# A change to a kernel

A Trainium2 kernel in Tile. Each change is traced through the code before it is run; then its result is given, and at the end why.

## The inputs

From the reference program:

~~~python
D_MODEL = 1024
BATCH = 1
SEQ = 512
DEPTH = 2
DEC_BATCH = 8
DEC_SEQ = 8
PAST_LEN = 2048
PAGE_SIZE = 128
N_EVEN = (DEPTH + 1) // 2
N_ODD = DEPTH // 2
CONV_A_DIM = D_MODEL // 2
CONV_A_WIDTH = 31
HEAD_DIM = 64
N_Q_HEADS = (D_MODEL // 2) // HEAD_DIM
N_KV_HEADS = N_Q_HEADS // 4
WINDOW = 128
ROPE_DIM = HEAD_DIM // 4
ROPE_THETA = 500000.0
IN_EVEN = 2 * CONV_A_DIM + (N_Q_HEADS + 2 * N_KV_HEADS) * HEAD_DIM
OUT_EVEN_IN = CONV_A_DIM + N_Q_HEADS * HEAD_DIM
D_INNER = 2 * D_MODEL
SSM_HEAD_DIM = 64
SSM_HEADS = D_INNER // SSM_HEAD_DIM
SSM_STATE = 128
SSM_GROUPS = 4
SSM_CONV_WIDTH = 4
SSM_CONV_DIM = D_INNER + 2 * SSM_GROUPS * SSM_STATE
IN_ODD = D_INNER + SSM_CONV_DIM + SSM_HEADS
SSD_CHUNK = 128
D_FF = ((8 * D_MODEL // 3 + 255) // 256) * 256
FFN_CONV_WIDTH = 3
EPS = 1e-6
kernel_name = "hybrid_conformer_swa_mamba2_convffn_step"
~~~

The reference program's inputs, by name, type and shape:

~~~text
x_prompt: float32 [1, 512, 1024]
x_sample: float32 [8, 8, 1024]
state_conv_a: float32 [1, 8, 30, 512]
cache_win_k: float32 [1, 8, 128, 2, 64]
cache_win_v: float32 [1, 8, 128, 2, 64]
state_conv_c: float32 [1, 8, 3, 3072]
state_ssm: float32 [1, 8, 32, 64, 128]
state_ffn_conv: float32 [2, 8, 2, 2816]
norm_mix_e: float32 [1, 1024]
w_in_e: float32 [1, 1024, 1792]
conv_a_w: float32 [1, 31, 512]
conv_a_b: float32 [1, 512]
ln_a_g: float32 [1, 512]
ln_a_b: float32 [1, 512]
q_norm_g: float32 [1, 64]
k_norm_g: float32 [1, 64]
sinks: float32 [1, 8]
w_out_e: float32 [1, 1024, 1024]
norm_mix_o: float32 [1, 1024]
w_in_o: float32 [1, 1024, 5152]
conv_c_w: float32 [1, 4, 3072]
conv_c_b: float32 [1, 3072]
dt_bias: float32 [1, 32]
a_log: float32 [1, 32]
d_skip: float32 [1, 32]
gnorm_c: float32 [1, 2048]
w_out_o: float32 [1, 2048, 1024]
norm_ffn: float32 [2, 1024]
w_gate: float32 [2, 1024, 2816]
w_up: float32 [2, 1024, 2816]
ffn_conv_w: float32 [2, 3, 2816]
ffn_conv_b: float32 [2, 2816]
w_down: float32 [2, 2816, 1024]
~~~

## The kernel

This version passes the check below. Parts that the changes do not touch are left out, as marked.

~~~python
import numpy as np
import concourse.bass as bass
import concourse.tile as tile
from concourse import mybir
F32 = mybir.dt.float32
F32R = mybir.dt.float32r
AF = mybir.ActivationFunctionType
ALU = mybir.AluOpType
ADD, SUB, MUL, MAX, MIN = ALU.add, ALU.subtract, ALU.mult, ALU.max, ALU.min
P = 128
NP = 512
T = 576
HB = 288
DM = 1024
NF = 22
EPS = 1e-6
NEG = -1.0e30
HALF = (slice(0, HB), slice(HB, T))
PARTS = ((0, 8), (8, 15), (15, 22))
PV, _n = {}, 0
for _name, _w in (
    ("norm_e", 8), ("norm_o", 8), ("norm_f0", 8), ("norm_f1", 8),
    ("ca_w", 4 * 31), ("ca_b", 4), ("ln_g", 4), ("ln_b", 4), ("q_g", 1), ("k_g", 1),
    ("fw0", NF * 3), ("fb0", NF), ("fw1", NF * 3), ("fb1", NF),
    ("cc_w", 24 * 4), ("cc_b", 24), ("dsk", 16), ("gn", 16),
    ("sink_p", 8), ("sink_s", 2), ("dtb", 32), ("alog", 32),
):
    PV[_name] = _n
    _n += _w
NPV = _n
CV, _n = {}, 0
for _name, _w in (
    ("ident", 128), ("prot", 128), ("blk64", 128), ("blk2", 2), ("tri", 128), ("amask", 256),
    ("smask", 2 * 192), ("tris", 64), ("bmat", 64), ("bsel", 8), ("selx", 256), ("selm", 128),
):
    CV[_name] = _n
    _n += _w
NCV = _n
class Builder:
    NSLOT = 56
    def __init__(self, nc, tc, d, stack):
        self.nc, self.tc, self.d = nc, tc, d
        self.const = stack.enter_context(tc.tile_pool(name="const", bufs=1))
        self.xp = stack.enter_context(tc.tile_pool(name="xp", bufs=1))
        self.wp = stack.enter_context(tc.tile_pool(name="wp", bufs=1))
        self.sp = stack.enter_context(tc.tile_pool(name="sp", bufs=1))
        self.mp = stack.enter_context(tc.tile_pool(name="mp", bufs=1))
        self.pp = stack.enter_context(tc.tile_pool(name="pp", bufs=1, space=bass.MemoryType.PSUM))
        self.dp = stack.enter_context(tc.tile_pool(name="dp", bufs=1, space=bass.MemoryType.DRAM))
        self.idle = list(range(self.NSLOT))
        self.used = {}
    def S(self, name, n=T, dt=F32, rows=P):
        i = self.idle.pop(0)
        t = self.sp.tile([rows, n], dt, tag=f"s{i}", bufs=1, name=name)
        self.used[id(t)] = (i, t)
        return t
    def free(self, *tiles):
        for t in tiles:
            if isinstance(t, (list, tuple)):
                self.free(*t)
            else:
                self.idle.append(self.used.pop(id(t))[0])
    def Z(self, name, n, rows=P, bufs=2):
        return self.mp.tile([rows, n], F32, tag=name, bufs=bufs, name=name)
    def ps(self, name="ps"):
        return self.pp.tile([P, 512], F32, tag="aux", bufs=4, name=name)
    def pm(self):
        return self.pp.tile([P, 512], F32, tag="mm", bufs=4, name="mm")
    def pv(self, name, i=0, n=1):
        o = PV[name] + i
        return self.par[:, o:o + n]
    def cv(self, name, i=0, n=None, rows=P):
        o = CV[name] + i
        return self.cst[0:rows, o:o + n]
    def setup(self):
        nc, d = self.nc, self.d
        self.par = self.const.tile([P, NPV], F32, name="par")
        nc.scalar.dma_start(self.par, d["par"])
        self.x = []
        for k in range(8):
            t = self.xp.tile([P, T], F32, tag=f"x{k}", bufs=1, name=f"x{k}")
            (nc.scalar if k % 2 else nc.sync).dma_start(t, d["x"][k])
            self.x.append(t)
        self.cst = self.const.tile([P, NCV], F32, name="cst")
        nc.scalar.dma_start(self.cst, d["cst"])
        self.o1024 = self.const.tile([P, P], F32, name="o1024")
        nc.gpsimd.memset(self.o1024, 1.0 / DM)
        self.o512 = self.const.tile([P, P], F32, name="o512")
        nc.gpsimd.memset(self.o512, 1.0 / 512)
        self.ones = self.const.tile([P, P], F32, name="ones")
        nc.gpsimd.memset(self.ones, 1.0)
        self.eps = self.const.tile([P, 1], F32, name="eps")
        nc.gpsimd.memset(self.eps, EPS)
        self.ident = self.cv("ident", 0, 128)
    def weights(self, src, n):
        nc = self.nc
        raw = self.wp.tile([P, 1024], F32, tag="wr", bufs=3, name="wr")
        nc.sync.dma_start(raw[:, :n], src)
        hi = self.wp.tile([P, 1024], F32R, tag="wh", bufs=3, name="wh")
        lo = self.wp.tile([P, 1024], F32R, tag="wl", bufs=3, name="wl")
        nc.scalar.activation(hi[:, :n], raw[:, :n], AF.Copy)
        nc.vector.tensor_tensor(lo[:, :n], raw[:, :n], hi[:, :n].bitcast(F32), op=SUB)
        return hi, lo
    def mm3(self, out, w, blocks, xs, sl, m=P):
        nc = self.nc
        hi, lo = w
        n = len(blocks)
        for i, (b, (xh, xl)) in enumerate(zip(blocks, xs)):
            ws = slice(b * m, (b + 1) * m)
            nc.tensor.matmul(out, hi[:, ws], xh[:, sl], start=i == 0, stop=False)
            nc.tensor.matmul(out, hi[:, ws], xl[:, sl], start=False, stop=False)
            nc.tensor.matmul(out, lo[:, ws], xh[:, sl], start=False, stop=i == n - 1)
    def pair(self, name):
        return self.S(name + "h", T, F32R), self.S(name + "l", T, F32R)
    def split(self, src, out, sl=slice(0, T)):
        nc = self.nc
        h, l = out
        nc.scalar.activation(h[:, sl], src, AF.Copy)
        nc.vector.tensor_tensor(l[:, sl], src, h[:, sl].bitcast(F32), op=SUB)
    def rstd(self, out, mean_ps, sl):
        nc = self.nc
        nc.scalar.activation(out[:, sl], mean_ps, AF.Sqrt, bias=self.eps)
        nc.vector.reciprocal(out[:, sl], out[:, sl])
    def sq_add(self, acc, src, first, sl):
        nc = self.nc
        if first:
            nc.scalar.activation(acc[:, sl], src, AF.Square)
        else:
            t = self.S("sq")
            nc.scalar.activation(t[:, sl], src, AF.Square)
            nc.vector.tensor_tensor(acc[:, sl], acc[:, sl], t[:, sl], op=ADD)
            self.free(t)
    def norm_begin(self, gname, early):
        self.gname, self.early = gname, early
        self.ssq, self.rs = self.S("ssq"), self.S("rs")
        self.h = [self.pair("h") for _ in range(8)]
    def norm_tile(self, m, sl):
        nc = self.nc
        x = self.x[m][:, sl]
        if self.early:
            g = self.pv(self.gname, m)
            h, l = self.h[m]
            nc.scalar.activation(h[:, sl], x, AF.Copy, scale=g)
            nc.vector.scalar_tensor_tensor(l[:, sl], x, g, h[:, sl].bitcast(F32), op0=MUL, op1=SUB)
        self.sq_add(self.ssq, x, m == 0, sl)
    def norm_half(self, half):
        nc = self.nc
        sl = HALF[half]
        pm = self.ps("pm")
        nc.tensor.matmul(pm[:, :HB], self.o1024, self.ssq[:, sl], start=True, stop=True)
        self.rstd(self.rs, pm[:, :HB], sl)
        if not self.early:
            for k in range(8):
                t = self.S("hf")
                nc.vector.scalar_tensor_tensor(t[:, sl], self.x[k][:, sl], self.pv(self.gname, k), self.rs[:, sl],
                                               op0=MUL, op1=MUL)
                self.split(t[:, sl], self.h[k], sl)
                self.free(t)
        if half == 1:
            self.free(self.ssq)
    def norm_end(self):
        self.free(self.rs, self.h)
    def units(self, todo, lead):
        for u0 in (0,) + tuple(range(lead, len(todo))):
            grp = todo[:lead] if u0 == 0 else todo[u0:u0 + 1]
            ws = [self.weights(src, 8 * m) for src, m, _ in grp]
            for half in (0, 1):
                for w, (src, m, evac) in zip(ws, grp):
                    p = self.pm()
                    self.mm3(p[:m, :HB], w, range(8), self.h, HALF[half], m)
                    evac(half, p)
    def add_x(self, m, half, p):
        nc = self.nc
        sl = HALF[half]
        nc.vector.tensor_tensor(self.x[m][:, sl], self.x[m][:, sl], p[:, :HB], op=ADD)
    def out_proj(self, srcs, xs, kper, norm=False, last_y=False):
        mper = 8 // len(srcs)
        ws = {}
        tail = (3 if mper == 1 else 4) if norm else 0
        order = [(m, hf) for m in range(8 - tail) for hf in (0, 1)]
        order += [(m, hf) for hf in (0, 1) for m in range(8 - tail, 8)]
        for m, hf in order:
            c = m // mper
            if c not in ws:
                ws[c] = self.weights(srcs[c], mper * kper * P)
            p = self.pm()
            self.mm3(p[:, :HB], ws[c], [(m % mper) * kper + k for k in range(kper)], xs, HALF[hf])
            self.add_x(m, hf, p)
            if norm:
                self.norm_tile(m, HALF[hf])
                if m == 7:
                    self.norm_half(hf)
            if last_y and hf == 1:
                self.nc.sync.dma_start(self.d["y"][m], self.x[m])
    def ffn(self, l, next_norm):
# ... lines 196 to 198 left out
        po = self.Z("fpo", NF * 2, bufs=1)
        sl_of, y_of = {}, {}
        gbuf = {}
        rs = self.rs
        bt = lambda ap: ap.rearrange("p (b t) -> p b t", t=8)
        def gate_evac(f):
            def go(half, p):
                if half == 0:
                    g = gbuf[f] = self.S("gbuf", 594)
                    gs = g[:, 514:594].rearrange("p (b c) -> p b c", c=10)
                    nc.gpsimd.memset(g[:, 0:2], 0.0)
                    nc.gpsimd.tensor_copy(gs[:, :, 0:2], hist[:, f * 16:f * 16 + 16].rearrange("p (b c) -> p b c", c=2))
                    nc.vector.tensor_tensor(g[:, 2:290], p[:, :HB], rs[:, :HB], op=MUL)
                    return
                g = gbuf.pop(f)
                gs = g[:, 514:594].rearrange("p (b c) -> p b c", c=10)
                nc.vector.tensor_tensor(g[:, 290:514], p[:, 0:224], rs[:, HB:NP], op=MUL)
                nc.vector.tensor_tensor(gs[:, :, 2:10], bt(p[:, 224:288]), bt(rs[:, NP:]), op=MUL)
                nc.gpsimd.tensor_copy(so[:, f * 16:f * 16 + 16].rearrange("p (b c) -> p b c", c=2), gs[:, :, 8:10])
                nc.gpsimd.tensor_copy(po[:, f * 2:f * 2 + 2], g[:, 512:514])
                cv = self.S("gconv", 594)
                w = lambda k: self.pv(f"fw{l}", f * 3 + k)
                nc.vector.tensor_scalar(cv[:, :592], g[:, 0:592], w(0), None, op0=MUL)
                for k in (1, 2):
                    nc.vector.scalar_tensor_tensor(cv[:, :592], g[:, k:592 + k], w(k), cv[:, :592], op0=MUL, op1=ADD)
                sl = sl_of[f] = self.S("gsilu")
                b = self.pv(f"fb{l}", f)
                nc.scalar.activation(sl[:, :NP], cv[:, :NP], AF.Silu, bias=b)
                nc.scalar.activation(bt(sl[:, NP:]), cv[:, 514:594].rearrange("p (b c) -> p b c", c=10)[:, :, 0:8],
                                     AF.Silu, bias=b)
                nc.vector.tensor_tensor(sl, sl, rs, op=MUL)
                self.free(g, cv)
            return go
        def up_evac(f):
            def go(half, p):
                sl = sl_of[f]
                nc.vector.tensor_tensor(sl[:, HALF[half]], p[:, :HB], sl[:, HALF[half]], op=MUL)
                if half == 1:
                    y_of[f] = self.pair("y")
                    self.split(sl, y_of[f])
                    self.free(sl_of.pop(f))
            return go
        G = lambda f: (d["w_gate"][l, f], P, gate_evac(f))
        U = lambda f: (d["w_up"][l, f], P, up_evac(f))
        lead = 3
        self.units([G(f) for f in range(lead)], lead)
        for a, b in PARTS:
            for f in range(a, b):
                self.units([U(f)] + ([G(f + lead)] if f + lead < NF else []), 1)
            last = b == NF
            if last:
                nc.sync.dma_start(d["ffn_s"][l], so)
                nc.sync.dma_start(d["ffn_p"][l], po)
                self.free(so, hist)
                self.norm_end()
                if next_norm:
                    self.norm_begin(*next_norm)
            self.out_proj([d["w_down"][l, m][:, a * P:b * P] for m in range(8)], [y_of[f] for f in range(a, b)],
                          b - a, last and next_norm is not None, last and next_norm is None)
            self.free([y_of.pop(f) for f in range(a, b)])
    def mix0(self):
        nc, d = self.nc, self.d
        self.norm_begin("norm_e", True)
        for k in range(8):
            self.norm_tile(k, slice(0, T))
        for half in (0, 1):
            self.norm_half(half)
        rs = self.rs
        cos, sin = self.S("cos"), self.S("sin")
        cas = [self.S("cas", 608) for _ in range(2)]
        cas_v = [cas[i // 2][:, (i % 2) * 304:(i % 2) * 304 + 304].rearrange("p (b c) -> p b c", c=38) for i in range(4)]
        for i in range(4):
            nc.gpsimd.dma_start(cas_v[i][:, :, 0:30], d["ca_hist"][i])
        nc.scalar.dma_start(cos, d["cos"])
        nc.scalar.dma_start(sin, d["sin"])
        cap = [self.S("cap", 542) for _ in range(4)]
        ca = [self.S("ca") for _ in range(4)]
        sg = {}
        bt = lambda ap: ap.rearrange("p (b t) -> p b t", t=8)
        def a_gate(i):
            def go(half, p):
                if half == 0:
                    sg[i] = self.S("sg")
                    nc.gpsimd.memset(cap[i][:, 0:30], 0.0)
                sl = HALF[half]
                s = sg[i][:, sl]
                nc.vector.tensor_tensor(s, p[:, :HB], rs[:, sl], op=MUL)
                nc.scalar.activation(s, s, AF.Sigmoid)
                nc.vector.tensor_tensor(s, s, rs[:, sl], op=MUL)
            return go
        def a_val(i):
            def go(half, p):
                s = sg[i]
                if half == 0:
                    nc.vector.tensor_tensor(cap[i][:, 30:318], p[:, :HB], s[:, :HB], op=MUL)
                else:
                    nc.vector.tensor_tensor(cap[i][:, 318:542], p[:, :224], s[:, HB:NP], op=MUL)
                    nc.vector.tensor_tensor(cas_v[i][:, :, 30:38], bt(p[:, 224:288]), bt(s[:, NP:]), op=MUL)
                    nc.gpsimd.dma_start(d["ca_p"][i], cap[i][:, 512:542])
                    nc.gpsimd.dma_start(d["ca_s"][i], cas_v[i][:, :, 8:38])
                    self.free(sg.pop(i))
            return go
        pq, pk = (self.Z(n_, P, bufs=1) for n_ in ("pq", "pk"))
        nc.vector.tensor_scalar(pq, self.cv("prot", 0, P), self.pv("q_g"), None, op0=MUL)
        nc.vector.tensor_scalar(pk, self.cv("prot", 0, P), self.pv("k_g"), None, op0=MUL)
        def rope(src, g, prot, dst_p, dst_s):
            t2 = self.S("rt2")
            nc.vector.scalar_tensor_tensor(t2, src, g, cos, op0=MUL, op1=MUL)
            t1 = self.S("rt1")
            for half in (0, 1):
                pr = self.ps("pr")
                nc.tensor.matmul(pr[:, :HB], prot, src[:, HALF[half]], start=True, stop=True)
                nc.vector.tensor_tensor(t1[:, HALF[half]], pr[:, :HB], sin[:, HALF[half]], op=MUL)
            nc.vector.tensor_tensor(dst_p, t2[:, :NP], t1[:, :NP], op=ADD)
            nc.vector.tensor_tensor(dst_s, bt(t2[:, NP:]), bt(t1[:, NP:]), op=ADD)
            self.free(t2, t1)
        rsq = self.Z("rsq", 36, bufs=1)
        qg = {}
        qf = [self.S("qf", NP) for _ in range(4)]
        qss = self.S("qss", NP)
        qs, sqs = qss[:, 0:256], qss[:, 256:512]
        qs_v, sqs_v = (a.rearrange("p (b j t) -> p b j t", j=4, t=8) for a in (qs, sqs))
        def q_evac(j):
            def go(half, p):
                if half == 0:
                    qg[j] = self.S("qg")
                sl = HALF[half]
                nc.vector.tensor_tensor(qg[j][:, sl], p[:, :HB], rs[:, sl], op=MUL)
                if half == 0:
                    return
                qsq = self.S("qsq", NP)
                nc.scalar.activation(qsq, qg[j][:, :NP], AF.Square)
                nc.scalar.activation(sqs_v[:, :, j, :], bt(qg[j][:, NP:]), AF.Square)
                rq = self.ps("rq")
                for c in range(4):
                    nc.tensor.matmul(rq[:, 2 * c:2 * c + 2], qsq[:, c * P:(c + 1) * P], self.cv("blk2", 0, 2),
                                     start=True, stop=True)
                rv = rsq[:, 0:32].rearrange("p (c k j) -> p c k j", k=2, j=4)
                nc.vector.tensor_copy(rv[:, :, :, j], rq[:, 0:8].rearrange("p (c k) -> p c k", k=2))
                rope(qg[j], self.pv("q_g"), pq, qf[j], qs_v[:, :, j, :])
                self.free(qg.pop(j), qsq)
            return go
        kf, vf = self.S("kf"), self.S("vf")
        kg, ksq, krs = self.S("kg"), self.S("ksq"), self.S("krs")
        def k_evac(half, p):
            sl = HALF[half]
            nc.vector.tensor_tensor(kg[:, sl], p[:, :HB], rs[:, sl], op=MUL)
            nc.scalar.activation(ksq[:, sl], kg[:, sl], AF.Square)
            pm = self.ps("pm")
            nc.tensor.matmul(pm[:, :HB], self.cv("blk64", 0, P), ksq[:, sl], start=True, stop=True)
            self.rstd(krs, pm[:, :HB], sl)
            if half == 1:
                rope(kg, self.pv("k_g"), pk, kf[:, :NP], bt(kf[:, NP:]))
                nc.vector.tensor_tensor(kf, kf, krs, op=MUL)
                nc.gpsimd.dma_start(d["wk_p"], kf[:, NP - P:NP])
                nc.gpsimd.dma_start(d["wk_s"], kf[:, NP:])
        vt, vts = self.S("vt", NP), self.Z("vts", P, bufs=1)
        def v_evac(half, p):
            sl = HALF[half]
            nc.vector.tensor_tensor(vf[:, sl], p[:, :HB], rs[:, sl], op=MUL)
            if half == 1:
                nc.gpsimd.dma_start(d["wv_p"], vf[:, NP - P:NP])
                nc.gpsimd.dma_start(d["wv_s"], vf[:, NP:])
                pt = self.ps("pt")
                for c in range(4):
                    nc.tensor.transpose(pt[:, c * P:(c + 1) * P], vf[:, c * P:(c + 1) * P], self.ident)
                nc.scalar.activation(vt, pt, AF.Copy)
                pt = self.ps("pt")
                nc.tensor.transpose(pt[0:64, 0:P], vf[:, NP:], self.ident)
                nc.scalar.activation(vts[0:64, :], pt[0:64, 0:P], AF.Copy)
        todo = []
        for i in range(4):
            todo += [(d["w_in_e"][4 + i], P, a_gate(i)), (d["w_in_e"][i], P, a_val(i))]
        todo += [(d["w_in_e"][12], P, k_evac), (d["w_in_e"][13], P, v_evac)]
        todo += [(d["w_in_e"][8 + j], P, q_evac(j)) for j in range(4)]
        self.units(todo, 2)
        self.free(kg, ksq, krs, vf, cos, sin)
        self.norm_end()
        rq = self.ps("rq")
        for bh in range(2):
            nc.tensor.matmul(rq[:, 2 * bh:2 * bh + 2], sqs[:, bh * P:(bh + 1) * P], self.cv("blk2", 0, 2),
                             start=True, stop=True)
        nc.vector.tensor_copy(rsq[:, 32:36], rq[:, 0:4])
        nc.scalar.activation(rsq, rsq, AF.Sqrt, bias=self.eps)
        nc.vector.reciprocal(rsq, rsq)
        nc.vector.tensor_scalar(rsq, rsq, 0.125, None, op0=MUL)
        nsink = self.Z("nsink", 10, bufs=1)
        nc.vector.tensor_scalar(nsink[:, 0:8], self.pv("sink_p", 0, 8), -1.0, None, op0=MUL)
        nc.vector.tensor_scalar(nsink[:, 8:10], self.pv("sink_s", 0, 2), -1.0, None, op0=MUL)
        oh = [self.pair("o") for _ in range(4)]
        def softmax(scores, masks, scl, sinks, nsinks, width):
            n = len(scores)
            mx, den = self.Z("mx", 4, bufs=4), self.Z("den", 4, bufs=4)
            neg, es = self.Z("neg", 4, bufs=4), self.Z("es", 4, bufs=4)
            sm = []
            for i, s in enumerate(scores):
                t = self.S("sm", width)
                nc.vector.tensor_tensor_reduce(t, s, masks, 1.0, -3.0e38, op0=ADD, op1=MAX, accum_out=mx[:, i:i + 1])
                sm.append(t)
            nc.vector.scalar_tensor_tensor(neg[:, :n], mx[:, :n], -1.0, scl, op0=MUL, op1=MUL)
            nc.vector.tensor_tensor(neg[:, :n], neg[:, :n], nsinks, op=MIN)
            nc.vector.tensor_tensor(es[:, :n], neg[:, :n], sinks, op=ADD)
            nc.scalar.activation(es[:, :n], es[:, :n], AF.Exp)
            for i, t in enumerate(sm):
                nc.scalar.activation(t, t, AF.Exp, bias=neg[:, i:i + 1], scale=scl[:, i:i + 1], accum_out=den[:, i:i + 1])
            nc.vector.tensor_tensor(den[:, :n], den[:, :n], es[:, :n], op=ADD)
            nc.vector.reciprocal(den[:, :n], den[:, :n])
            for i, t in enumerate(sm):
                nc.scalar.activation(t, t, AF.Copy, scale=den[:, i:i + 1])
            return sm
        for n in range(4):
            po = self.ps("po")
            for kv in range(2):
                rows = slice(kv * 64, kv * 64 + 64)
                k0 = max(n - 1, 0) * P
                width = (n + 1) * P - k0
                scores = []
                for j in range(4):
                    if j % 2 == 0:
                        p = self.ps("sc")
                    o = p[:, (j % 2) * width:(j % 2 + 1) * width]
                    nc.tensor.matmul(o, qf[j][rows, n * P:(n + 1) * P], kf[rows, k0:k0 + width], start=True, stop=True)
                    scores.append(o)
                c0 = n * 8 + kv * 4
                pr = softmax(scores, self.cv("amask", 256 - width, width), rsq[:, c0:c0 + 4],
                             self.pv("sink_p", kv * 4, 4), nsink[:, kv * 4:kv * 4 + 4], width)
                nch = width // P
                for c in range(nch):
                    pt = self.ps("pt")
                    for j in range(4):
                        nc.tensor.transpose(pt[:, j * P:(j + 1) * P], pr[j][:, c * P:(c + 1) * P], self.ident)
                    ptb = self.S("ptb", NP)
                    nc.scalar.activation(ptb, pt, AF.Copy)
                    ch = k0 // P + c
                    nc.tensor.matmul(po[rows, :], vt[:, ch * P + kv * 64:ch * P + kv * 64 + 64], ptb,
                                     start=c == 0, stop=c == nch - 1)
                    self.free(ptb)
                self.free(pr)
            for j in range(4):
                self.split(po[:, j * P:(j + 1) * P], oh[j], slice(n * P, (n + 1) * P))
        kct = [self.S("kct", 512) for _ in range(2)]
        vc = [self.S("vc", 512) for _ in range(2)]
        for i in range(2):
            nc.sync.dma_start(kct[i], d["kct"][i])
            nc.sync.dma_start(vc[i], d["vc"][i])
        po = self.ps("po")
        for bh in range(2):
            for kv in range(2):
                rows = slice(kv * 64, kv * 64 + 64)
                p = self.ps("sc")
                for b4 in range(4):
                    b = bh * 4 + b4
                    nc.tensor.matmul(p[b4 * 32:b4 * 32 + 32, 0:P], qs[rows, b * 32:b * 32 + 32],
                                     kct[bh][rows, b4 * P:(b4 + 1) * P], start=True, stop=True)
                nc.tensor.matmul(p[:, P:192], qs[rows, bh * P:(bh + 1) * P], kf[rows, NP:], start=True, stop=True)
                c0 = 32 + bh * 2 + kv
                pr, = softmax([p[:, 0:192]], self.cv("smask", bh * 192, 192), rsq[:, c0:c0 + 1],
                              self.pv("sink_s", kv), nsink[:, 8 + kv:9 + kv], 192)
                pt = self.ps("pt")
                nc.tensor.transpose(pt[:, 0:P], pr[:, 0:P], self.ident)
                nc.tensor.transpose(pt[0:64, P:2 * P], pr[:, P:192], self.ident)
                ptb = self.S("ptb", NP)
                nc.scalar.activation(ptb[:, 0:P], pt[:, 0:P], AF.Copy)
                nc.scalar.activation(ptb[0:64, P:2 * P], pt[0:64, P:2 * P], AF.Copy)
                o = po[rows, bh * P:(bh + 1) * P]
                nc.tensor.matmul(o, vts[0:64, kv * 64:kv * 64 + 64], ptb[0:64, P:2 * P], start=True, stop=False)
                for b4 in range(4):
                    nc.tensor.matmul(o[:, b4 * 32:b4 * 32 + 32],
                                     vc[bh][:, b4 * P + kv * 64:b4 * P + kv * 64 + 64],
                                     ptb[:, b4 * 32:b4 * 32 + 32], start=False, stop=b4 == 3)
                self.free(pr, ptb)
        po_v = po[:, 0:256].rearrange("p (b j t) -> p b j t", j=4, t=8)
        for j in range(4):
            h, l = oh[j]
            nc.scalar.activation(bt(h[:, NP:]), po_v[:, :, j, :], AF.Copy)
            nc.vector.tensor_tensor(bt(l[:, NP:]), po_v[:, :, j, :], bt(h[:, NP:].bitcast(F32)), op=SUB)
        self.out_proj([d["w_out_e"][1, c] for c in range(4)], oh, 4)
        self.free(oh, kct, vc, qf, qss, kf, vt)
        for i in range(4):
            a = ca[i]
            for k in range(31):
                w = self.pv("ca_w", i * 31 + k)
                for o, s in ((a[:, :NP], cap[i][:, k:k + NP]), (bt(a[:, NP:]), cas_v[i][:, :, k:k + 8])):
                    if k == 0:
                        nc.vector.tensor_scalar(o, s, w, self.pv("ca_b", i), op0=MUL, op1=ADD)
                    else:
                        nc.vector.scalar_tensor_tensor(o, s, w, o, op0=MUL, op1=ADD)
        lrs = self.S("lrs")
        cc = [self.pair("c") for _ in range(4)]
        for half in (0, 1):
            sl = HALF[half]
            pm = self.ps("pm")
            for i in range(4):
                nc.tensor.matmul(pm[:, :HB], self.o512, ca[i][:, sl], start=i == 0, stop=i == 3)
            for i in range(4):
                nc.vector.tensor_tensor(ca[i][:, sl], ca[i][:, sl], pm[:, :HB], op=SUB)
            pm = self.ps("pm")
            for i in range(4):
                t = self.S("sq", HB)
                nc.scalar.activation(t, ca[i][:, sl], AF.Square)
                nc.tensor.matmul(pm[:, :HB], self.o512, t, start=i == 0, stop=i == 3)
                self.free(t)
            self.rstd(lrs, pm[:, :HB], sl)
            for i in range(4):
                nc.vector.scalar_tensor_tensor(ca[i][:, sl], ca[i][:, sl], self.pv("ln_g", i), lrs[:, sl], op0=MUL, op1=MUL)
                nc.scalar.activation(ca[i][:, sl], ca[i][:, sl], AF.Silu, bias=self.pv("ln_b", i))
                self.split(ca[i][:, sl], cc[i], sl)
        self.norm_begin("norm_f0", True)
        self.out_proj([d["w_out_e"][0, c] for c in range(4)], cc, 4, True)
        self.free(cc, ca, cap, cas, lrs)
        nc.gpsimd.dma_start(d["wk_old"], d["kc_nat"])
        nc.gpsimd.dma_start(d["wv_old"], d["vc_nat"])
    def mix1(self):
        nc, d = self.nc, self.d
        hist, so = self.S("chist"), self.S("cso")
        nc.sync.dma_start(hist, d["cc_hist"])
        po = self.Z("cpo", 72, bufs=1)
        cbuf = {}
        bt = lambda ap: ap.rearrange("p (b t) -> p b t", t=8)
        def conv_evac(i, dst):
            def go(half, p):
                w = lambda k: self.pv("cc_w", i * 4 + k)
                if half == 0:
                    g, cv = cbuf[i] = self.S("cbuf", 603), self.S("cconv", 603)
                    gs = g[:, 515:603].rearrange("p (b c) -> p b c", c=11)
                    nc.gpsimd.memset(g[:, 0:3], 0.0)
                    nc.gpsimd.tensor_copy(gs[:, :, 0:3], hist[:, i * 24:i * 24 + 24].rearrange("p (b c) -> p b c", c=3))
                    nc.scalar.activation(g[:, 3:291], p[:, :HB], AF.Copy)
                    return
                g, cv = cbuf.pop(i)
                gs = g[:, 515:603].rearrange("p (b c) -> p b c", c=11)
                nc.scalar.activation(g[:, 291:515], p[:, 0:224], AF.Copy)
                nc.scalar.activation(gs[:, :, 3:11], bt(p[:, 224:288]), AF.Copy)
                nc.gpsimd.tensor_copy(so[:, i * 24:i * 24 + 24].rearrange("p (b c) -> p b c", c=3), gs[:, :, 8:11])
                nc.gpsimd.tensor_copy(po[:, i * 3:i * 3 + 3], g[:, 512:515])
                nc.scalar.activation(cv[:, :600], g[:, 0:600], AF.Copy, scale=w(0))
                for k in (1, 2, 3):
                    nc.vector.scalar_tensor_tensor(cv[:, :600], g[:, k:600 + k], w(k), cv[:, :600], op0=MUL, op1=ADD)
                b = self.pv("cc_b", i)
                nc.scalar.activation(dst[:, :NP], cv[:, :NP], AF.Silu, bias=b)
                nc.scalar.activation(bt(dst[:, NP:T]), cv[:, 515:603].rearrange("p (b c) -> p b c", c=11)[:, :, 0:8],
                                     AF.Silu, bias=b)
                self.free(g, cv)
            return go
        dtr = self.S("dtr", T, rows=32)
        def dt_evac(half, p):
            nc.scalar.activation(dtr[:, HALF[half]], p[0:32, :HB], AF.Copy)
        bfm, cfm, xss = {}, {}, {}
        def bc_units(g):
            bfm[g], cfm[g] = self.S("bfm"), self.S("cfm", 608)
            nc.gpsimd.memset(cfm[g][:, T:608], 0.0)
            return [(d["w_in_o"][32 + g], P, conv_evac(16 + g, bfm[g])),
                    (d["w_in_o"][36 + g], P, conv_evac(20 + g, cfm[g]))]
        def x_units(g):
            xss[g] = [self.S("xs") for _ in range(4)]
            return [(d["w_in_o"][16 + 4 * g + t], P, conv_evac(4 * g + t, xss[g][t])) for t in range(4)]
        self.units([(d["w_dt"], 32, dt_evac)] + bc_units(0), 3)
        W = 160
        pt = self.ps("pt")
# ... lines 558 to 563 left out
        bias = self.pv("dtb", 0, 32)
# ... lines 565 to 616 left out
        pt = self.ps("pt")
# ... lines 618 to 620 left out
        pt = self.ps("pt")
        nc.tensor.transpose(pt[0:32, 0:64], ac[0:64, 128:160], self.ident[0:64, 0:64])
        nc.scalar.activation(acr[:, NP:], pt[0:32, 0:64], AF.Copy)
        acd = self.dp.tile([32, T], F32, name="acd")
# ... lines 625 to 628 left out
        for g in range(4):
            bf, cf, xs = bfm.pop(g), cfm.pop(g), xss.pop(g)
            hs = lambda c: slice(c * 32 + 8 * g, c * 32 + 8 * g + 8)
            pt = self.ps("pt")
# ... lines 633 to 636 left out
            pt = self.ps("pt")
# ... lines 638 to 655 left out
                pt = self.ps("pt")
# ... lines 657 to 661 left out
            H = []
# ... lines 663 to 709 left out
            for t in range(4):
# ... lines 711 to 733 left out
                for bh in range(2):
                    nc.tensor.matmul(ysp[:, t * 64:t * 64 + 64], yo[bh][:, t * P:(t + 1) * P], self.cv("selm", bh * 64, 64),
                                     start=False, stop=bh == 1)
                y = xs[t]
                dk = self.pv("dsk", 4 * g + t)
                nc.vector.scalar_tensor_tensor(y[:, :NP], y[:, :NP], dk, yp, op0=MUL, op1=ADD)
                nc.vector.scalar_tensor_tensor(y[:, NP:], y[:, NP:], dk, ysp[:, t * 64:t * 64 + 64], op0=MUL, op1=ADD)
            self.free(bf, cf, cbm, xdt, H, es, yo)
            yv = xs
            ssq, rs = self.S("gssq"), self.S("grs")
            def z_evac(t):
                def go(half, p):
                    sl = HALF[half]
                    zs = self.S("zs", HB)
                    nc.scalar.activation(zs, p[:, :HB], AF.Silu)
                    nc.vector.tensor_tensor(yv[t][:, sl], yv[t][:, sl], zs, op=MUL)
                    self.sq_add(ssq, yv[t][:, sl], t == 0, sl)
                    self.free(zs)
                return go
            self.units([(d["w_in_o"][4 * g + t], P, z_evac(t)) for t in range(4)], 1)
            ys = [self.pair("y") for _ in range(4)]
            for half in (0, 1):
                sl = HALF[half]
                pm = self.ps("pm")
                nc.tensor.matmul(pm[:, :HB], self.o512, ssq[:, sl], start=True, stop=True)
                self.rstd(rs, pm[:, :HB], sl)
                for t in range(4):
                    nc.vector.scalar_tensor_tensor(yv[t][:, sl], yv[t][:, sl], self.pv("gn", 4 * g + t), rs[:, sl], op0=MUL, op1=MUL)
                    self.split(yv[t][:, sl], ys[t], sl)
            self.free(ssq, rs, xs)
            if g < 3:
                self.units(bc_units(g + 1), 1)
                self.units(x_units(g + 1), 1)
            else:
                nc.sync.dma_start(d["cc_s"], so)
                nc.sync.dma_start(d["cc_p"], po)
                self.free(so, hist)
                self.norm_end()
                self.norm_begin("norm_f1", True)
            self.out_proj([d["w_out_o"][g, c] for c in range(4)], ys, 4, g == 3)
            self.free(ys)
def build(nc, tc, d):
    from contextlib import ExitStack
    with ExitStack() as stack:
        b = Builder(nc, tc, d, stack)
        b.setup()
        b.mix0()
        b.ffn(0, ("norm_o", False))
        b.mix1()
        b.ffn(1, None)
def constants():
    f = np.float32
    c = np.zeros((P, NCV), f)
    def put(name, a, i=0):
        c[:a.shape[0], CV[name] + i:CV[name] + i + a.shape[1]] = a
    put("ident", np.eye(P, dtype=f))
    prot = np.zeros((P, P), f)
    for o in (0, 64):
# ... lines 792 to 795 left out
    half = np.arange(P) // 64
    put("blk64", (half[:, None] == half[None, :]).astype(f) / f(64))
    put("blk2", (half[:, None] == np.arange(2)[None, :]).astype(f) / f(64))
    s, l = np.arange(P)[:, None], np.arange(P)[None, :]
    put("tri", (s <= l).astype(f))
# ... lines 801 to 817 left out
    pos = np.concatenate([np.arange(NP), np.tile(2048 + np.arange(8), 8)]).astype(f)
# ... lines 819 to 825 left out
def kernel(**inputs):
    import concourse.bacc as bacc
    from concourse.bass_utils import run_bass_kernel_spmd
    I = {k: np.asarray(v) for k, v in inputs.items()}
    cc = np.ascontiguousarray
    def chan(a):
        c = a.shape[-1]
        a = a.reshape(-1, c // P, P)
        return a.transpose(2, 1, 0).reshape(P, -1)
    def pack(w):
        k, m = w.shape
        return cc(w.reshape(k // P, P, m // P, P).transpose(2, 1, 0, 3).reshape(m // P, P, k))
    def pack_out(w, groups):
        return cc(w.reshape(groups, 4, P, 4, 2, P).transpose(0, 3, 2, 4, 1, 5).reshape(groups, 4, P, 1024))
    perm = np.concatenate([np.r_[j * 64:j * 64 + 64, (j + 4) * 64:(j + 4) * 64 + 64] for j in range(4)])
    x = np.concatenate([I["x_prompt"].reshape(NP, DM), I["x_sample"].reshape(64, DM)])
    par = np.concatenate([
        chan(I["norm_mix_e"]), chan(I["norm_mix_o"]), chan(I["norm_ffn"][0]), chan(I["norm_ffn"][1]),
        chan(I["conv_a_w"][0]), chan(I["conv_a_b"]), chan(I["ln_a_g"]), chan(I["ln_a_b"]),
        np.tile(I["q_norm_g"][0], 2)[:, None], np.tile(I["k_norm_g"][0], 2)[:, None],
# ... lines 846 to 848 left out
        np.tile(np.repeat(I["sinks"][0].reshape(2, 4), 8, axis=1), (1, 4)).T,
        np.broadcast_to(I["dt_bias"][0][None, :], (P, 32)), np.broadcast_to(I["a_log"][0][None, :], (P, 32)),
    ], axis=1)
    cst, cos, sin = constants()
    w_in_e = I["w_in_e"][0]
    w_in_e = np.concatenate([w_in_e[:, :1024], w_in_e[:, 1024:1536][:, perm], w_in_e[:, 1536:]], axis=1)
# ... lines 855 to 884 left out
    for name, a in ins.items():
        a = arrays["in_" + name] = cc(a)
        d[name] = nc.dram_tensor("in_" + name, a.shape, mybir.dt.from_np(a.dtype), kind="ExternalInput").ap()
    for name, shape in outs.items():
        d[name] = nc.dram_tensor("out_" + name, shape, F32, kind="ExternalOutput").ap()
# ... lines 890 to 894 left out
    win = lambda old, new: np.concatenate(
        [o[old].reshape(8, 120, 2, 64), o[new].reshape(2, 64, 8, 8).transpose(2, 3, 0, 1)], axis=1)[None]
# ... lines 897 to 910 left out
~~~

## The check

Each version is built for the chip and then run in the instruction-level simulator with its race detector on. The run must end, and the outputs must be finite and agree with the reference within bounds. A version can fail by a data race, a semaphore race, a deadlock, NaN or inf, wrong values, a read of memory that it has not written, or a refusal by the build. The simulator fills memory that was never written with NaN and refuses most reads of bytes that still belong to an earlier tile. Tile gives a tile its slot at its first write; tiles of one tag take their slots in the order in which the code first writes them, while other ready work may be reordered; a deadlock over slots is found when the kernel is built. The race detector takes semaphore waits and drains, with what follows from them, as order. Queue order serves between TensorE's matmuls and transposes, except in the row-tile case below; on another engine it does not order a compute instruction's write after an earlier compute instruction's read, whatever the distance. It also counts as data races, when nothing orders them, two engines on one PSUM bank and 32-partition quadrant, reads included; two matmuls from different row tiles of one tiling mode into one bank and quadrant; and two Pool instructions in which different Q7 cores both read or both write the same 16 partitions, the cores being counted from each operand's start partition. A wait on an engine's compute instruction covers its earlier compute instructions. Most reads of SBUF or PSUM bytes last written under another tensor's name are refused, padding included.

## Change 1, to the kernel above

~~~diff
--- before.py
+++ after.py
@@ -37,7 +37,8 @@
     _n += _w
 NCV = _n
 class Builder:
-    NSLOT = 56
+    NSLOT = 47
+    EXTRA = 9
     def __init__(self, nc, tc, d, stack):
         self.nc, self.tc, self.d = nc, tc, d
         self.const = stack.enter_context(tc.tile_pool(name="const", bufs=1))
@@ -51,7 +52,8 @@
         self.used = {}
     def S(self, name, n=T, dt=F32, rows=P):
         i = self.idle.pop(0)
-        t = self.sp.tile([rows, n], dt, tag=f"s{i}", bufs=1, name=name)
+        pool = self.sp if i < self.NSLOT else self.ep
+        t = pool.tile([rows, n], dt, tag=f"s{i}", bufs=1, name=name)
         self.used[id(t)] = (i, t)
         return t
     def free(self, *tiles):
@@ -81,17 +83,18 @@
             t = self.xp.tile([P, T], F32, tag=f"x{k}", bufs=1, name=f"x{k}")
             (nc.scalar if k % 2 else nc.sync).dma_start(t, d["x"][k])
             self.x.append(t)
-        self.cst = self.const.tile([P, NCV], F32, name="cst")
-        nc.scalar.dma_start(self.cst, d["cst"])
-        self.o1024 = self.const.tile([P, P], F32, name="o1024")
+        self.eps = self.const.tile([P, 1], F32, name="eps")
+        nc.gpsimd.memset(self.eps, EPS)
+        self.o1024 = self.const.tile([P, 1], F32, name="o1024")
         nc.gpsimd.memset(self.o1024, 1.0 / DM)
         self.o512 = self.const.tile([P, P], F32, name="o512")
         nc.gpsimd.memset(self.o512, 1.0 / 512)
         self.ones = self.const.tile([P, P], F32, name="ones")
         nc.gpsimd.memset(self.ones, 1.0)
-        self.eps = self.const.tile([P, 1], F32, name="eps")
-        nc.gpsimd.memset(self.eps, EPS)
+        self.cst = self.const.tile([P, NCV], F32, name="cst")
         self.ident = self.cv("ident", 0, 128)
+    def setup_consts(self):
+        self.nc.scalar.dma_start(self.cst[:, 128:], self.d["cst"][:, 128:])
     def weights(self, src, n):
         nc = self.nc
         raw = self.wp.tile([P, 1024], F32, tag="wr", bufs=3, name="wr")
@@ -117,10 +120,29 @@
         h, l = out
         nc.scalar.activation(h[:, sl], src, AF.Copy)
         nc.vector.tensor_tensor(l[:, sl], src, h[:, sl].bitcast(F32), op=SUB)
-    def rstd(self, out, mean_ps, sl):
+    def rstd(self, out, accs, col, sl):
         nc = self.nc
-        nc.scalar.activation(out[:, sl], mean_ps, AF.Sqrt, bias=self.eps)
-        nc.vector.reciprocal(out[:, sl], out[:, sl])
+        w = col.shape[-1]
+        c96 = lambda c: slice(sl.start + 96 * c, sl.start + 96 * c + 96)
+        pt = self.ps("pt")
+        for c in range(3):
+            for i, a in enumerate(accs):
+                nc.tensor.matmul(pt[0:96, c * w:c * w + w], a[:, c96(c)], col, start=i == 0, stop=i == len(accs) - 1)
+        r = self.Z("rs_r", 6, bufs=2)[0:96, 0:3 * w]
+        nc.scalar.activation(r, pt[0:96, 0:3 * w], AF.Sqrt, bias=self.eps[0:96])
+        nc.vector.reciprocal(r, r)
+        pr = self.ps("pr")
+        for k in range(w):
+            dg = self.S("dg")
+            nc.vector.tensor_tensor(dg[0:96, :HB].rearrange("p (c t) -> p c t", t=96),
+                                    self.ident[0:96, 0:96].unsqueeze(1).broadcast_to([96, 3, 96]),
+                                    r[:, k::w].unsqueeze(2).broadcast_to([96, 3, 96]), op=MUL)
+            if w == 1:
+                nc.tensor.matmul(pr[:, :HB], self.ones[0:96, :], dg[0:96, :HB], start=True, stop=True)
+            else:
+                nc.tensor.matmul(pr[k * 64:k * 64 + 64, :HB], self.ones[0:96, 0:64], dg[0:96, :HB], start=True, stop=True)
+            self.free(dg)
+        nc.scalar.activation(out[:, sl], pr[:, :HB], AF.Copy)
     def sq_add(self, acc, src, first, sl):
         nc = self.nc
         if first:
@@ -146,9 +168,7 @@
     def norm_half(self, half):
         nc = self.nc
         sl = HALF[half]
-        pm = self.ps("pm")
-        nc.tensor.matmul(pm[:, :HB], self.o1024, self.ssq[:, sl], start=True, stop=True)
-        self.rstd(self.rs, pm[:, :HB], sl)
+        self.rstd(self.rs, [self.ssq], self.o1024, sl)
         if not self.early:
             for k in range(8):
                 t = self.S("hf")
@@ -261,9 +281,11 @@
         self.norm_begin("norm_e", True)
         for k in range(8):
             self.norm_tile(k, slice(0, T))
+        nc.scalar.dma_start(self.ident, d["cst"][:, 0:128])
         for half in (0, 1):
             self.norm_half(half)
         rs = self.rs
+        self.setup_consts()
         cos, sin = self.S("cos"), self.S("sin")
         cas = [self.S("cas", 608) for _ in range(2)]
         cas_v = [cas[i // 2][:, (i % 2) * 304:(i % 2) * 304 + 304].rearrange("p (b c) -> p b c", c=38) for i in range(4)]
@@ -271,14 +293,15 @@
             nc.gpsimd.dma_start(cas_v[i][:, :, 0:30], d["ca_hist"][i])
         nc.scalar.dma_start(cos, d["cos"])
         nc.scalar.dma_start(sin, d["sin"])
-        cap = [self.S("cap", 542) for _ in range(4)]
-        ca = [self.S("ca") for _ in range(4)]
+        cap = []
+        ca = [self.S("ca") for _ in range(2)]
         sg = {}
         bt = lambda ap: ap.rearrange("p (b t) -> p b t", t=8)
         def a_gate(i):
             def go(half, p):
                 if half == 0:
                     sg[i] = self.S("sg")
+                    cap.append(self.S("cap", 542))
                     nc.gpsimd.memset(cap[i][:, 0:30], 0.0)
                 sl = HALF[half]
                 s = sg[i][:, sl]
@@ -344,9 +367,7 @@
             sl = HALF[half]
             nc.vector.tensor_tensor(kg[:, sl], p[:, :HB], rs[:, sl], op=MUL)
             nc.scalar.activation(ksq[:, sl], kg[:, sl], AF.Square)
-            pm = self.ps("pm")
-            nc.tensor.matmul(pm[:, :HB], self.cv("blk64", 0, P), ksq[:, sl], start=True, stop=True)
-            self.rstd(krs, pm[:, :HB], sl)
+            self.rstd(krs, [ksq], self.cv("blk2", 0, 2), sl)
             if half == 1:
                 rope(kg, self.pv("k_g"), pk, kf[:, :NP], bt(kf[:, NP:]))
                 nc.vector.tensor_tensor(kf, kf, krs, op=MUL)
@@ -366,14 +387,11 @@
                 pt = self.ps("pt")
                 nc.tensor.transpose(pt[0:64, 0:P], vf[:, NP:], self.ident)
                 nc.scalar.activation(vts[0:64, :], pt[0:64, 0:P], AF.Copy)
-        todo = []
-        for i in range(4):
-            todo += [(d["w_in_e"][4 + i], P, a_gate(i)), (d["w_in_e"][i], P, a_val(i))]
-        todo += [(d["w_in_e"][12], P, k_evac), (d["w_in_e"][13], P, v_evac)]
-        todo += [(d["w_in_e"][8 + j], P, q_evac(j)) for j in range(4)]
-        self.units(todo, 2)
+        pair = lambda i: [(d["w_in_e"][4 + i], P, a_gate(i)), (d["w_in_e"][i], P, a_val(i))]
+        qkv = [(d["w_in_e"][12], P, k_evac), (d["w_in_e"][13], P, v_evac)]
+        qkv += [(d["w_in_e"][8 + j], P, q_evac(j)) for j in range(4)]
+        self.units(pair(0) + pair(1) + qkv, 2)
         self.free(kg, ksq, krs, vf, cos, sin)
-        self.norm_end()
         rq = self.ps("rq")
         for bh in range(2):
             nc.tensor.matmul(rq[:, 2 * bh:2 * bh + 2], sqs[:, bh * P:(bh + 1) * P], self.cv("blk2", 0, 2),
@@ -406,36 +424,51 @@
             for i, t in enumerate(sm):
                 nc.scalar.activation(t, t, AF.Copy, scale=den[:, i:i + 1])
             return sm
-        for n in range(4):
-            po = self.ps("po")
-            for kv in range(2):
-                rows = slice(kv * 64, kv * 64 + 64)
-                k0 = max(n - 1, 0) * P
-                width = (n + 1) * P - k0
-                scores = []
+        pos = {}
+        def scores(n, kv):
+            rows = slice(kv * 64, kv * 64 + 64)
+            k0 = max(n - 1, 0) * P
+            width = (n + 1) * P - k0
+            sc = []
+            for j in range(4):
+                if j % 2 == 0:
+                    p = self.ps("sc")
+                o = p[:, (j % 2) * width:(j % 2 + 1) * width]
+                nc.tensor.matmul(o, qf[j][rows, n * P:(n + 1) * P], kf[rows, k0:k0 + width], start=True, stop=True)
+                sc.append(o)
+            c0 = n * 8 + kv * 4
+            return softmax(sc, self.cv("amask", 256 - width, width), rsq[:, c0:c0 + 4],
+                           self.pv("sink_p", kv * 4, 4), nsink[:, kv * 4:kv * 4 + 4], width)
+        def values(n, kv, pr):
+            rows = slice(kv * 64, kv * 64 + 64)
+            if kv == 0:
+                pos[n] = self.ps("po")
+            po = pos[n]
+            k0 = max(n - 1, 0)
+            nch = n + 1 - k0
+            for c in range(nch):
+                pt = self.ps("pt")
                 for j in range(4):
-                    if j % 2 == 0:
-                        p = self.ps("sc")
-                    o = p[:, (j % 2) * width:(j % 2 + 1) * width]
-                    nc.tensor.matmul(o, qf[j][rows, n * P:(n + 1) * P], kf[rows, k0:k0 + width], start=True, stop=True)
-                    scores.append(o)
-                c0 = n * 8 + kv * 4
-                pr = softmax(scores, self.cv("amask", 256 - width, width), rsq[:, c0:c0 + 4],
-                             self.pv("sink_p", kv * 4, 4), nsink[:, kv * 4:kv * 4 + 4], width)
-                nch = width // P
-                for c in range(nch):
-                    pt = self.ps("pt")
-                    for j in range(4):
-                        nc.tensor.transpose(pt[:, j * P:(j + 1) * P], pr[j][:, c * P:(c + 1) * P], self.ident)
-                    ptb = self.S("ptb", NP)
-                    nc.scalar.activation(ptb, pt, AF.Copy)
-                    ch = k0 // P + c
-                    nc.tensor.matmul(po[rows, :], vt[:, ch * P + kv * 64:ch * P + kv * 64 + 64], ptb,
-                                     start=c == 0, stop=c == nch - 1)
-                    self.free(ptb)
-                self.free(pr)
-            for j in range(4):
-                self.split(po[:, j * P:(j + 1) * P], oh[j], slice(n * P, (n + 1) * P))
+                    nc.tensor.transpose(pt[:, j * P:(j + 1) * P], pr[j][:, c * P:(c + 1) * P], self.ident)
+                ptb = self.S("ptb", NP)
+                nc.scalar.activation(ptb, pt, AF.Copy)
+                ch = k0 + c
+                nc.tensor.matmul(po[rows, :], vt[:, ch * P + kv * 64:ch * P + kv * 64 + 64], ptb,
+                                 start=c == 0, stop=c == nch - 1)
+                self.free(ptb)
+            self.free(pr)
+            if kv == 1:
+                for j in range(4):
+                    self.split(po[:, j * P:(j + 1) * P], oh[j], slice(n * P, (n + 1) * P))
+        todo = [(n, kv) for n in range(4) for kv in range(2)]
+        ready = []
+        for it in todo:
+            ready.append((it, scores(*it)))
+            if len(ready) > 1:
+                (n, kv), pr = ready.pop(0)
+                values(n, kv, pr)
+        (n, kv), pr = ready.pop(0)
+        values(n, kv, pr)
         kct = [self.S("kct", 512) for _ in range(2)]
         vc = [self.S("vc", 512) for _ in range(2)]
         for i in range(2):
@@ -472,18 +505,28 @@
             h, l = oh[j]
             nc.scalar.activation(bt(h[:, NP:]), po_v[:, :, j, :], AF.Copy)
             nc.vector.tensor_tensor(bt(l[:, NP:]), po_v[:, :, j, :], bt(h[:, NP:].bitcast(F32)), op=SUB)
+        self.units(pair(2) + pair(3), 1)
+        self.norm_end()
         self.out_proj([d["w_out_e"][1, c] for c in range(4)], oh, 4)
         self.free(oh, kct, vc, qf, qss, kf, vt)
         for i in range(4):
-            a = ca[i]
+            seg = self.segp.tile([P, 72 * 38], F32, tag="seg", bufs=2, name="seg")
+            sv = seg.rearrange("p (g c) -> p g c", c=38)
+            src = cap[i][:, 0:38].copy()
+            win = bass.AP(tensor=src.tensor, offset=src.offset, ap=[list(src.ap[0]), [8, 64], [1, 38]])
+            nc.scalar.activation(sv[:, 0:64, :], win, AF.Copy)
+            nc.scalar.activation(sv[:, 64:72, :], cas_v[i], AF.Copy)
+            if i > 1:
+                ca.append(self.S("ca"))
+            a = bt(ca[i])
             for k in range(31):
                 w = self.pv("ca_w", i * 31 + k)
-                for o, s in ((a[:, :NP], cap[i][:, k:k + NP]), (bt(a[:, NP:]), cas_v[i][:, :, k:k + 8])):
-                    if k == 0:
-                        nc.vector.tensor_scalar(o, s, w, self.pv("ca_b", i), op0=MUL, op1=ADD)
-                    else:
-                        nc.vector.scalar_tensor_tensor(o, s, w, o, op0=MUL, op1=ADD)
+                if k == 0:
+                    nc.vector.tensor_scalar(a, sv[:, :, 0:8], w, self.pv("ca_b", i), op0=MUL, op1=ADD)
+                else:
+                    nc.vector.scalar_tensor_tensor(a, sv[:, :, k:k + 8], w, a, op0=MUL, op1=ADD)
         lrs = self.S("lrs")
+        csq = [self.S("csq") for _ in range(4)]
         cc = [self.pair("c") for _ in range(4)]
         for half in (0, 1):
             sl = HALF[half]
@@ -492,20 +535,16 @@
                 nc.tensor.matmul(pm[:, :HB], self.o512, ca[i][:, sl], start=i == 0, stop=i == 3)
             for i in range(4):
                 nc.vector.tensor_tensor(ca[i][:, sl], ca[i][:, sl], pm[:, :HB], op=SUB)
-            pm = self.ps("pm")
             for i in range(4):
-                t = self.S("sq", HB)
-                nc.scalar.activation(t, ca[i][:, sl], AF.Square)
-                nc.tensor.matmul(pm[:, :HB], self.o512, t, start=i == 0, stop=i == 3)
-                self.free(t)
-            self.rstd(lrs, pm[:, :HB], sl)
+                nc.scalar.activation(csq[i][:, sl], ca[i][:, sl], AF.Square)
+            self.rstd(lrs, csq, self.o512[:, 0:1], sl)
             for i in range(4):
                 nc.vector.scalar_tensor_tensor(ca[i][:, sl], ca[i][:, sl], self.pv("ln_g", i), lrs[:, sl], op0=MUL, op1=MUL)
                 nc.scalar.activation(ca[i][:, sl], ca[i][:, sl], AF.Silu, bias=self.pv("ln_b", i))
                 self.split(ca[i][:, sl], cc[i], sl)
         self.norm_begin("norm_f0", True)
         self.out_proj([d["w_out_e"][0, c] for c in range(4)], cc, 4, True)
-        self.free(cc, ca, cap, cas, lrs)
+        self.free(cc, ca, cap, cas, lrs, csq)
         nc.gpsimd.dma_start(d["wk_old"], d["kc_nat"])
         nc.gpsimd.dma_start(d["wv_old"], d["vc_nat"])
     def mix1(self):
@@ -754,9 +793,7 @@
             ys = [self.pair("y") for _ in range(4)]
             for half in (0, 1):
                 sl = HALF[half]
-                pm = self.ps("pm")
-                nc.tensor.matmul(pm[:, :HB], self.o512, ssq[:, sl], start=True, stop=True)
-                self.rstd(rs, pm[:, :HB], sl)
+                self.rstd(rs, [ssq], self.o512[:, 0:1], sl)
                 for t in range(4):
                     nc.vector.scalar_tensor_tensor(yv[t][:, sl], yv[t][:, sl], self.pv("gn", 4 * g + t), rs[:, sl], op0=MUL, op1=MUL)
                     self.split(yv[t][:, sl], ys[t], sl)
@@ -777,7 +814,10 @@
     with ExitStack() as stack:
         b = Builder(nc, tc, d, stack)
         b.setup()
-        b.mix0()
+        with tc.tile_pool(name="segp", bufs=1) as b.segp:
+            b.mix0()
+        b.ep = stack.enter_context(tc.tile_pool(name="ep", bufs=1))
+        b.idle += range(b.NSLOT, b.NSLOT + b.EXTRA)
         b.ffn(0, ("norm_o", False))
         b.mix1()
         b.ffn(1, None)
~~~

### Trace

**1. Hunks in order.**
- `NSLOT = 47`, `EXTRA = 9`: `S` uses pool `sp` for indices below 47 and `ep` above.
- `setup`: `eps` moves up, `o1024` shrinks to `[P, 1]`, and the `cst` load is split into columns 0:128 (issued in `mix0`) and 128: (`setup_consts`).
- `rstd`: now takes square accumulators and a column, reduces to 96 rows, takes the root there and broadcasts back through a diagonal. Touches `aux` banks, new `rs_r`, a temporary `dg`.
- `norm_half`, `k_evac`, layer norm and `gn` call the new `rstd`.
- `mix0`: `cap` grows in `a_gate`; two `ca` come late; conv pairs 2 and 3 run after attention; `norm_end` moves.
- Attention is split into `scores` and `values`, one step apart.
- Conv reads `seg`, built from windows of `cap` and from `cas_v`. `csq` is new.
- `build`: `segp` lives over `mix0`; then `ep` opens.

**2. Does `mix0` run out of 47 indices?** An empty `idle` would raise in `pop(0)`.
- `norm_begin` takes 18, with `sq` 19; after `ssq` goes, 17 remain (`rs`, 16 of `h`).
- cos, sin 19; `cas` 21; `ca` 23; `qf` 27; `qss` 28; `kf`, `vf` 30; `kg`, `ksq`, `krs` 33; `vt` 34.
- Pairs 0 and 1 leave two `cap`: 36. `q_evac` adds `qg`, `qsq`, `rt2`, `rt1`: 40.
- `self.free(kg, ksq, krs, vf, cos, sin)` gives 30; `oh` gives 38.
- Attention: two `pr` sets of 4 make 46, and `ptb` makes 47. The last index is used and none is missing.
- Afterwards `kct`, `vc` 42, one `sm` and `ptb` 44; pairs 2 and 3 reach 45 and leave 44. `norm_end` gives 27, the free after `out_proj` gives 8.
- Conv: `ca` 10, `lrs` 11, `csq` 15, `cc` 23, `norm_begin` 41, `sq` 42.

It fits exactly. In `mix1` the added `dg` coexists with `ssq`, `rs`, four `xs`, eight `ys`; the later `bc_units` and `x_units` already hold eight `ys`, two, four, and two conv buffers beside the same rest, so they need one more than the new point. No new peak there.

**3. Can exact use of the slots make a cycle?** Call the nine idle ones i1..i9. `scores(0,0)` takes i1–i4, `scores(0,1)` i5–i8, `ptb` i9. `values(0,0)` returns i9, then i1–i4. `scores(1,0)` takes i9, i1, i2, i3; their new writes need only the transposes and the `po` matmul of `values(0,0)`, which come earlier and need none of the new tiles. A middle trip, `values(1,1)` after `scores(2,0)`, has the same form, and the last `values(3,1)` has no scores behind it. No cycle.

**4. `aux`, four bufs.** `po` is first written after the first `pt` and `ptb`, and stays live through the next `scores`. Live at worst: `po`, two `sc`, one `pt`: four. The `sc` are released by `tensor_tensor_reduce`, which needs `sm` slots already shown free and one of the four `mx` slots. `pos[n+1]` is made only after `values(n, 1)` split `pos[n]`. In `rstd`, `pt` and `pr` add at most two, with the caller's `pm` already evacuable.

**5. Accumulation and row tiles.** In `rstd`, the `i` loop is inside `c`, so each group finishes before the next `start=True`. The PSUM page of the Trainium skill says that flag clears bits and not data, so finished columns survive. For `w == 2`, the two `pr` matmuls have K=96 from partition 0 and outputs at 0 and 64: distinct column tiles, one row tile. In attention, `scores` for kv 0 and 1 use row tiles 0 and 64 but separate `sc` tiles; reuse of a bank waits for its DVE reader. `po[rows, :]` always has K=128, and its halves are different quadrants.

**6. Arithmetic of `rstd`.** Half 1 starts at 288: chunks 288, 384, 480, ending at 576. `pt[p, c*w+k]` is the mean of token 96c+p; `r[:, k::w]` picks columns k, w+k, 2w+k. `dg[p, c, t]` is nonzero at p=t, so `ones` gives r at column 96c+t on every row. `o1024` is 1/1024, `o512[:, 0:1]` 1/512, `blk2` 1/64 by head half, matching `blk64`. All is finite, and only rows 0:96 of `dg`, written over 288 columns, are read. The DVE product has both SBUF inputs at partition 0, so the different-quadrant hang rule does not apply.

**7. Is anything read before it is written?** `ident` is loaded before the first `norm_half`; every other `cv` use in `mix0` follows `self.setup_consts()`. `eps`, `ones` and `o1024` are memset in `setup`. `a_gate(i)` appends `cap` in order 0, 1, 2, 3, before `cap[i]` is indexed. With lead 1, `units` takes `todo[:1]`, then 1, 2, 3.

**8. The window.** `[[..,128],[8, 64],[1, 38]]`: first window 0:38, window 31 is 248:286, window 63 is 504:542, the row's end. `cap` is written 0:30, 30:318, 318:542. Later dims stay within one partition's row, as the SBUF page requires. `src.tensor` is the `cap` tile's tensor, so the read carries its name. `cas_v[i]` has 0:30 from DMA and 30:38 from `a_val`. With `sv[:, :, k:k + 8]`, group g, token t reads 8g+t+k; k=30 ends at 38. Outputs are 72·8 = 576, samples at 64:72. Correct for both streams.

**9. Moved frees.** `rs` and `h` stay until after `units(pair(2) + pair(3), 1)`. `out_proj` changes `self.x` only then, while `h` was built earlier. `ca[2]` and `ca[3]` are appended before use; `csq` halves are squared before their `rstd`.

**10. Space.** Two `seg` take 2·10944 = 21888 bytes; nine slots of 608 floats take 9·2432 = 21888. Rounding `seg` to 128 bytes would add 128, and `o1024` gave back about 480 against the small `rs_r`. Part of `mix1`'s small tiles is unseen, so no full sum is formed; growth is slight at most. `ep` overlays `segp`, whose pool closed first, and the first `ep` writes follow `seg`'s releases. Columns read in `gbuf` (0:594) are all written.

**11. Weighing.** Nothing found fails. The riskiest new access is the hand-built window over `cap`, closed by `[8, 64], [1, 38]` ending at 542 and by `tensor=src.tensor`; next is the count of 47, closed by `self.free(kg, ksq, krs, vf, cos, sin)`. The left-out lines do not bear on it as far as printed. The forecast is a pass.

Verdict before the run: it passes the check (chance of passing: 83 in 100).

### Result

The version passed the check.

## Why change 1 passed

A near version read memory that it had not written, or went out of bounds:

~~~text
RuntimeError: Attempt to read data for sbuf tensor cst_101 (id: 19) accessed memory that's uninitialized
~~~

From that version to this one:

~~~diff
--- before.py
+++ after.py
@@ -95,5 +95,5 @@
         self.ident = self.cv("ident", 0, 128)
     def setup_consts(self):
-        self.nc.scalar.dma_start(self.cst, self.d["cst"])
+        self.nc.scalar.dma_start(self.cst[:, 128:], self.d["cst"][:, 128:])
     def weights(self, src, n):
         nc = self.nc
@@ -282,4 +282,5 @@
         for k in range(8):
             self.norm_tile(k, slice(0, T))
+        nc.scalar.dma_start(self.ident, d["cst"][:, 0:128])
         for half in (0, 1):
             self.norm_half(half)
~~~

The riskiest point is the constant table. The new `rstd` reads `self.ident[0:96, 0:96]`, a slice of `cst`, to build `dg`, and `norm_half` runs it before `self.setup_consts()`. In the kernel before the change, `setup` loaded all of `cst` first, and the old `rstd` needed no identity.

The near version had only `self.nc.scalar.dma_start(self.cst, self.d["cst"])` inside `setup_consts`. Both `norm_half` calls therefore came earlier in the code than any write of `cst`. Tile orders a read behind writes that the code has already issued, and here there were none. The message names `cst_101` as uninitialized. It does not name the reader; that is likely the multiply into `dg`, the only printed use of `cst` ahead of that load.

This version issues `nc.scalar.dma_start(self.ident, d["cst"][:, 0:128])` before the `for half in (0, 1)` loop. `self.ident` is `cv("ident", 0, 128)`, which is columns 0 to 127, so it covers the 96 columns read. `setup_consts` then loads `self.cst[:, 128:]`, and the two loads together fill the table without overlap. The printed uses of the other columns in `mix0` come after it.

The deciding rule is that most reads need an earlier write of those bytes. It comes from the check's text and the message.

On a chip. No chip run of this version is shown, and a pass in the simulator leaves that open.

The trace in hindsight. The forecast was right. Step 7 decided it: `ident` "is loaded before the first `norm_half`", and the other `cv` uses follow `self.setup_consts()`. Recounts agree: 38 + 4 + 4 + 1 = 47 indices at the attention peak, the last window 504 to 542, and 2·10944 = 9·2432 = 21888 bytes. Step 10 formed no full sum and partly rested on left-out `mix1` lines, and it assumed that every `ep` slot is 608 wide; the pass settles that the build had space. It also settles the slot-cycle doubt of step 3 and the `aux` doubt of step 4.

To carry over. When a constant load is moved later or split, list every reader of the table, including a helper newly made to use it, and check that the columns it reads are loaded earlier in the code than its first call.
